# A change to a kernel

A Trainium2 kernel in raw Bass. Each change is traced through the code before it is run; then its result is given, and at the end why.

## The inputs

From the reference program:

~~~python
D_MODEL = 1024
BATCH = 1
SEQ = 256
DEPTH = 2
GLA_HEADS = 4
GLA_DK = 128
GLA_DV = 256
GLA_RANK = 16
GLA_TAU = 16.0
GLA_CHUNK = 64
DIL_PATTERN = ((128, 1), (512, 4), (2048, 16))
DIL_HEADS = 8
DIL_HD = 64
ROPE_THETA = 10000.0
N_EXPERTS = 16
N_GROUPS = 4
EXPERTS_PER_GROUP = N_EXPERTS // N_GROUPS
TOP_K = 2
D_FF = 1024
LN_EPS = 1e-5
RMS_EPS = 1e-6
DN_ALPHA = (2 * DEPTH) ** 0.25
DN_BETA = (8 * DEPTH) ** -0.25
NEG_INF = -1e30
GLA_QK_W = GLA_HEADS * GLA_DK
GLA_V_W = GLA_HEADS * GLA_DV
N_DIL = len(DIL_PATTERN)
DIL_GROUP_W = DIL_HEADS * DIL_HD
N_BRANCH = 2
SPLITS = (GLA_QK_W, GLA_QK_W, GLA_V_W, GLA_V_W, GLA_RANK,
          N_DIL * DIL_GROUP_W, N_DIL * DIL_GROUP_W, N_DIL * DIL_GROUP_W, N_BRANCH * D_MODEL)
V_BLOCKS = (2, 7)
D_IN = sum(SPLITS)
SPLIT_POINTS = tuple(sum(SPLITS[:i + 1]) for i in range(len(SPLITS) - 1))
kernel_name = "hybrid_gla_dilated_gated_moe_deepnorm"
_drawn_inputs = setup_inputs
def setup_inputs(seed: int = 0) -> dict:
    key = jax.random.key(seed)
    ks = jax.random.split(key, 20)
    f32 = jnp.float32
    def nrm(k, shape, scale):
        return jax.random.normal(k, shape, f32) * scale
    x = nrm(ks[0], (BATCH, SEQ, D_MODEL), 1.0)
    offset = jax.random.randint(ks[1], (BATCH, 1), 0, SEQ)
    positions = (offset + jnp.arange(SEQ)[None, :]).astype(jnp.int32)
    col_scale = jnp.concatenate([jnp.full((n,), DN_BETA if i in V_BLOCKS else 1.0, f32)
                                 for i, n in enumerate(SPLITS)])
    w_in = nrm(ks[2], (DEPTH, D_MODEL, D_IN), D_MODEL ** -0.5) * col_scale
    w_alpha_up = nrm(ks[3], (DEPTH, GLA_RANK, GLA_QK_W), GLA_RANK ** -0.5)
    b_alpha = nrm(ks[4], (DEPTH, GLA_QK_W), 0.1)
    gla_norm = 1.0 + nrm(ks[5], (DEPTH, GLA_V_W), 0.02)
    w_gla_o = nrm(ks[6], (DEPTH, GLA_V_W, D_MODEL), GLA_V_W ** -0.5)
    w_att_o = nrm(ks[7], (DEPTH, DIL_GROUP_W, D_MODEL), DIL_GROUP_W ** -0.5)
    w_out = nrm(ks[8], (DEPTH, D_MODEL, D_MODEL), D_MODEL ** -0.5 * DN_BETA)
    ln1_g = 1.0 + nrm(ks[9], (DEPTH, D_MODEL), 0.02)
    ln1_b = nrm(ks[10], (DEPTH, D_MODEL), 0.02)
    w_router = nrm(ks[11], (D_MODEL, N_EXPERTS), D_MODEL ** -0.5)
    b_router = nrm(ks[12], (N_EXPERTS,), 0.01)
    w_e_gate = nrm(ks[13], (DEPTH, N_EXPERTS, D_MODEL, D_FF), D_MODEL ** -0.5)
    w_e_up = nrm(ks[14], (DEPTH, N_EXPERTS, D_MODEL, D_FF), D_MODEL ** -0.5)
    w_e_down = nrm(ks[15], (DEPTH, N_EXPERTS, D_FF, D_MODEL), D_FF ** -0.5 * DN_BETA)
    ln2_g = 1.0 + nrm(ks[16], (DEPTH, D_MODEL), 0.02)
    ln2_b = nrm(ks[17], (DEPTH, D_MODEL), 0.02)
    return {"x": x, "positions": positions, "w_in": w_in, "w_alpha_up": w_alpha_up,
            "b_alpha": b_alpha, "gla_norm": gla_norm, "w_gla_o": w_gla_o, "w_att_o": w_att_o,
            "w_out": w_out, "ln1_g": ln1_g, "ln1_b": ln1_b, "w_router": w_router,
            "b_router": b_router, "w_e_gate": w_e_gate, "w_e_up": w_e_up, "w_e_down": w_e_down,
            "ln2_g": ln2_g, "ln2_b": ln2_b}
def setup_inputs(seed=0):
    import zlib
    import numpy as np
    out = dict(_drawn_inputs(seed))
    spreads = {}
    factors = {}
    for name, (base, spread) in spreads.items():
        noise = np.random.default_rng([zlib.crc32(name.encode()), seed]).standard_normal(out[name].shape)
        drawn = base * np.exp(spread * noise) if base else spread * noise
        out[name] = __import__('jax').numpy.asarray(drawn.astype(out[name].dtype))
    for name, factor in factors.items():
        out[name] = (out[name] * factor).astype(out[name].dtype)
    return out
~~~

## The kernel

This version passes the check below. Parts that the changes do not touch are left out, as marked.

~~~python
from contextlib import ExitStack
import numpy as np
import concourse.bass as bass
from concourse import mybir
F32 = mybir.dt.float32
F16 = mybir.dt.float16
I32 = mybir.dt.int32
U32 = mybir.dt.uint32
ALU = mybir.AluOpType
ACT = mybir.ActivationFunctionType
AX = mybir.AxisListType
P = 128
TOK = 256
TT = TOK // P
DM = 1024
KT = DM // P
DEPTH = 2
HEADS, DK, DV, RANK, TAU = 4, 128, 256, 16, 16.0
CHUNK = 64
NCH = TOK // CHUNK
GROUPS, AH, HD = 3, 8, 64
E, EG, SLOTS = 16, 4, 64
PAIRS = E // 2
FF = 1024
LN_EPS, RMS_EPS = 1e-5, 1e-6
ALPHA = float((2 * DEPTH) ** 0.25)
NEG = -1e30
A_COL = 2 * HEADS * DK + 2 * HEADS * DV
D_COL = A_COL + RANK
RING = 6
CW = 4096
FRONT_CHUNKS = 24
PAIR_CHUNKS = 12
FRONT_ROUNDS = FRONT_CHUNKS // RING
STAGES = 3
PAIR_ROUNDS = PAIR_CHUNKS // STAGES
W_SCALE, X_SCALE = 64.0, 16.0
UNSCALE = 1.0 / (W_SCALE * X_SCALE)
TWO_PI_A = 6.28125
TWO_PI_B = 0.0019350051879882812
TWO_PI_C = float(2 * np.pi - TWO_PI_A - TWO_PI_B)
ROUND = 12582912.0
CONST = {}
# ... lines 44 to 49 left out
CONST_W = _at
# ... lines 51 to 53 left out
    def put(name, v):
        t[:, CONST[name][0]:CONST[name][1]] = v
# ... lines 56 to 77 left out
class Plan:
    def __init__(self, steps):
        self.start, self.size, n = {}, {}, 0
        for name, k in steps:
            assert name not in self.start, name
            self.start[name], self.size[name] = n, k
            n += k
        self.total = n
    def of(self, base):
        return lambda name, k=None: base * self.total + (self.start[name] + (self.size[name] if k is None else k))
UNITS = [(qt, h) for qt in range(TT) for h in range(AH)]
PE_PLAN = Plan(
# ... lines 90 to 104 left out
ACT_PLAN = Plan(
# ... lines 106 to 113 left out
DVE_PLAN = Plan(
# ... lines 115 to 119 left out
    + [(f"yg{j}", 1) for j in range(4)] + [(f"ya{j}", 2) for j in range(4)]
    + [(f"mo{c}{t}", 1) for c in range(2) for t in range(TT)]
    + [("ln1a", 7), ("ln1r", 1), ("ln1n0", 3), ("ln1n1", 3), ("x1T0", 1), ("x1T1", 1), ("xacc", 1)]
    + [("logits", 3), ("gate", 19), ("rank", 2), ("passes", 4), ("x_lo", 1), ("ln2a", 7), ("ln2r", 1), ("ln2n0", 3), ("ln2n1", 3)])
GATHER = [(h, k, part) for h in range(2) for k in range(KT) for part in range(2)]
PE_PASS = Plan([(f"xg{h}{k}{i}", 1) for h, k, i in GATHER] + [(f"g{t}{c}", 1) for t in range(TT) for c in range(2)])
ACT_PASS = Plan([(f"xg{h}{k}{i}", 1) for h, k, i in GATHER[0::2]]
                + [(f"g{t}{c}", 1) for t in range(TT) for c in range(2)])
DVE_PASS = Plan([("S0", 1), ("S1", 1), ("gated", 2)] + [(f"xg{h}{k}{i}", 1) for h, k, i in GATHER[1::2]] + [("next", 1)])
PE_PAIR = Plan([("yT0", 1), ("yT1", 1)] + [(f"y{t}{c}", 1) for t in range(TT) for c in range(2)])
ACT_PAIR = Plan([("silu0", 1), ("hh0", 1), ("silu1", 1), ("yT0", 1), ("hh1", 1), ("yT1", 1), ("yn0", 1), ("yn1", 1)])
DVE_PAIR = Plan([("x", 1), ("h0", 1), ("hl0", 1), ("h1", 1), ("hl1", 1), ("G", 1)]
                + [(f"y{t}{c}", 1) for t in range(TT) for c in range(2)])
PAIR_ORDER = [("gate", 0), ("up", 0), ("gate", 1), ("down", 0), ("up", 1), ("down", 1)]
def build(nc, x, positions, w_in, w_alpha_up, b_alpha, gla_norm, w_gla_o, w_att_o, w_out, ln1_g, ln1_b,
          w_router, b_router, w_e_gate, w_e_up, w_e_down, ln2_g, ln2_b, constants, out):
    with ExitStack() as ctx:
        def sb(name, shape, dt=F32):
            return ctx.enter_context(nc.sbuf_tensor(name, shape, dt))
        def sem(name):
            return ctx.enter_context(nc.semaphore(name))
        ctx.enter_context(nc.allow_non_contiguous_dma("small strided parameter loads"))
        ring = sb("ring", [P, RING, CW])
        x_nat = sb("x_nat", [P, TT, DM])
        xacc = sb("xacc", [P, TT, DM])
# ... lines 145 to 158 left out
        G_pair = sb("G_pair", [P, TOK])
# ... lines 160 to 176 left out
        bank = ctx.enter_context(nc.psum_tensor("bank", [P, 8, 512], F32))
        def part(a, width, pattern=None, **kw):
            v = area[:, a:a + width]
            return v.rearrange(pattern, **kw) if pattern else v
# ... lines 181 to 204 left out
        S = part(8192, 1024).bitcast(F16).rearrange("p (t e s) -> p t e s", t=TT, e=E)
        x_pair = part(9216, 1024).bitcast(F16).rearrange("p (k i s) -> p k i s", k=KT, i=2)
        G = part(10240, 2048, "p (r t) -> p r t", r=PAIRS)
# ... lines 208 to 210 left out
        yT = part(14336, 1024, "p (m j s) -> p m j s", m=8, j=2)
        yn = part(15360, 1024)
        def const(name, rows=P):
            a, b = CONST[name]
            return cst[0:rows, a:b]
# ... lines 216 to 219 left out
        def halves(b):
            return bank[:, b, :].rearrange("p (c t) -> p c t", c=2)
# ... lines 222 to 228 left out
        hi_done = sem("hi_done")
        split_done = sem("split_done")
        expert_done = sem("expert_done")
        x_ready = sem("x_ready")
        zeroed = sem("zeroed")
        rope_done = sem("rope_tables")
        rope_act = sem("rope_tables_act")
        pe_done, act_done, dve_done = sem("pe_done"), sem("act_done"), sem("dve_done")
        pe_pass, act_pass, dve_pass = sem("pe_pass"), sem("act_pass"), sem("dve_pass")
        pe_pair, act_pair, dve_pair = sem("pe_pair"), sem("act_pair"), sem("dve_pair")
        out_done = sem("out_done")
        apart_sem = sem("apart")
        block = ctx.enter_context(nc.Block())
        def apart(eng):
            eng.sem_inc(apart_sem, 1)
        def pass_loop(eng, layer, body, passes_reg):
            before = eng.snap(passes_reg)
            eng.wait_ge(dve_done, DVE_PLAN.of(layer)("passes"))
            apart(eng)
            n = eng.value_load(passes_sb[0:1, 0:1], min_val=1, max_val=TOK // SLOTS)
            with eng.Fori(0, n) as p:
                body(before + p)
            eng.reg_add(passes_reg, passes_reg, n)
# ... lines 252 to 263 left out
        def _(sp):
            passes_reg = sp.alloc_register("sp_passes")
            sp.reg_mov(passes_reg, 0)
            sp.dma_start(x_nat[:, :, :], x[0, :, :].rearrange("(t p) d -> p t d", p=P)).then_inc(setup_landed, 16)
            sp.dma_start(cst[:, :], constants).then_inc(setup_landed, 16)
            with sp.Fori(0, DEPTH) as layer:
                used = sp.snap(passes_reg) * (PAIRS * PAIR_CHUNKS)
                for c, (w, col, width) in enumerate(front):
                    if c < STAGES:
                        sp.wait_ge(split_done, used + (c + 1))
                    elif c < RING:
                        sp.wait_ge(expert_done, used + (c - STAGES + 1))
                    else:
                        sp.wait_ge(chunk_done, layer * FRONT_CHUNKS + (c - RING + 1))
                    src = w[:, bass.ds(layer, 1), :, col:col + width].rearrange("p o k c -> p (o k) c")
                    dst = ring[:, c % RING, :].rearrange("p (k c) -> p k c", c=width)
                    sp.dma_start(dst, src).then_inc(landed[c % RING], 16)
                sp.wait_ge(chunk_done, layer * FRONT_CHUNKS + (FRONT_CHUNKS - STAGES))
                def experts(q):
                    with sp.Fori(0, PAIRS) as pair:
                        n1 = (q * PAIRS + pair) * PAIR_CHUNKS
                        for c in range(PAIR_CHUNKS):
                            kind, j = PAIR_ORDER[c // 2]
                            sp.wait_ge(split_done, n1 + (c + 1))
                            src = expert_v[kind][:, bass.ds(layer * E + pair * 2 + j, 1), :,
                                                 (c % 2) * 512:(c % 2) * 512 + 512].rearrange("p o k c -> p (o k) c")
                            sp.dma_start(ring[:, c % STAGES, :].rearrange("p (k c) -> p k c", c=512), src)\
                              .then_inc(landed[c % STAGES], 16)
                pass_loop(sp, layer, experts, passes_reg)
            sp.wait_ge(x_ready, DEPTH + 1)
            sp.dma_start(out[0, :, :].rearrange("(t p) d -> p t d", p=P), x_nat[:, :, :]).then_inc(out_done, 16)
            sp.wait_ge(out_done, 16)
        @block.gpsimd
        def _(pool):
            pool.dma_start(w_r[:, :, :], w_router.rearrange("(k p) e -> p k e", p=P)).then_inc(router_landed, 16)
            pool.dma_start(b_r[:, :], b_router.rearrange("(o e) -> o e", o=1).partition_broadcast(P)
                           .rearrange("a o e -> a (o e)")).then_inc(router_landed, 16)
            pool.dma_start(cos[:, :].bitcast(I32), positions[0:1, :].partition_broadcast(P)
                           .rearrange("a o e -> a (o e)")).then_inc(router_landed, 16)
            with pool.Fori(0, DEPTH) as layer:
                pool.wait_ge(x_ready, layer + 1)
                apart(pool)
                pool.dma_start(w_a[:, :, :], w_in_v[:, bass.ds(layer, 1), :, A_COL:A_COL + RANK]
                               .rearrange("p o k c -> p (o k) c")).then_inc(small_landed, 16)
                pool.dma_start(w_au[:, :], w_alpha_up[bass.ds(layer, 1), :, :].rearrange("o r c -> (o r) c"))\
                    .then_inc(small_landed, 16)
                pool.dma_start(b_al[:, :], b_alpha[bass.ds(layer, 1), :].rearrange("o (h p) -> p (o h)", p=P))\
                    .then_inc(small_landed, 16)
                pool.dma_start(gnorm[:, :], gla_norm[bass.ds(layer, 1), :].rearrange("o (h p) -> p (o h)", p=P))\
                    .then_inc(small_landed, 16)
                nc.gpsimd.memset(attm, 0.0).then_inc(zeroed, 1)
                pool.dma_start(lnp[:, 0, :], ln1_g[bass.ds(layer, 1), :].partition_broadcast(P)
                               .rearrange("a o e -> a (o e)")).then_inc(ln1_landed, 16)
                pool.dma_start(lnp[:, 1, :], ln1_b[bass.ds(layer, 1), :].partition_broadcast(P)
                               .rearrange("a o e -> a (o e)")).then_inc(ln1_landed, 16)
                pool.wait_ge(dve_done, DVE_PLAN.of(layer)("ln1n1"))
                apart(pool)
                pool.dma_start(lnp[:, 0, :], ln2_g[bass.ds(layer, 1), :].partition_broadcast(P)
                               .rearrange("a o e -> a (o e)")).then_inc(ln2_landed, 16)
                pool.dma_start(lnp[:, 1, :], ln2_b[bass.ds(layer, 1), :].partition_broadcast(P)
                               .rearrange("a o e -> a (o e)")).then_inc(ln2_landed, 16)
        @block.tensor
        def _(pe):
# ... lines 327 to 332 left out
            def transposes(b, sources):
                for i, s in enumerate(sources):
                    mm = pe.transpose(bank[:, b, i * P:(i + 1) * P], s, ident)
                return mm
            with pe.Fori(0, DEPTH) as layer:
                Pn, A, D = PE_PLAN.of(layer), ACT_PLAN.of(layer), DVE_PLAN.of(layer)
                expert_rounds = pe.snap(passes_reg) * (PAIRS * PAIR_ROUNDS)
                def arrived(c):
                    n = layer * FRONT_ROUNDS + (c // RING + 1)
                    if c % RING < STAGES:
                        n = n + expert_rounds
                    pe.wait_ge(landed[c % RING], n * 16)
                def wide(c, width=512):
                    return ring[:, c % RING, :].rearrange("p (k c) -> p k c", c=width)
                def features(b, half, w, col, rhs, kt=KT):
                    for k in range(kt):
                        mm = pe.matmul(bank[:, b, half * TOK:(half + 1) * TOK], w[:, k, col:col + P], rhs[:, k, :],
                                       start=(k == 0), stop=(k == kt - 1))
                    return mm
                def tokens(b, t, w, lhs):
                    for k in range(KT):
                        mm = pe.matmul(bank[:, b, :], lhs[:, k, t * P:(t + 1) * P], w[:, k, :],
                                       start=(k == 0), stop=(k == KT - 1))
                    return mm
# ... lines 357 to 565 left out
                pe.matmul(bank[:, 7, 2 * E:3 * E], ones, sel[:, 0, :], start=True, stop=False)
                pe.matmul(bank[:, 7, 2 * E:3 * E], ones, sel[:, 1, :], start=False, stop=True).then_inc(pe_done, 1)
                def experts(q):
                    AP_, DP = ACT_PASS.of(q), DVE_PASS.of(q)
                    pe.wait_ge(dve_done, D("x_lo"))
                    pe.wait_ge(dve_pass, DP("S1"))
                    last_a, last_d = [None] * 3, [None] * 4
                    na = nd = 0
                    for n, (hf, k, i) in enumerate(GATHER):
# ... lines 575 to 580 left out
                        else:
                            if last_d[nd % 4]:
                                pe.wait_ge(dve_pass, DP(last_d[nd % 4]))
                            b, last_d[nd % 4] = 4 + nd % 4, step
                            nd += 1
# ... lines 586 to 589 left out
                        mm.then_inc(pe_pass, 1)
                    pe.wait_ge(dve_pass, DP("gated"))
                    for t in range(TT):
                        for c in range(2):
                            pe.wait_ge(act_pass, AP_(last_a[na % 3]))
                            transposes(na % 3, [S_gated[:, t, 2 * r:2 * r + 2, :].rearrange("p e s -> p (e s)")
                                                for r in range(4 * c, 4 * c + 4)]).then_inc(pe_pass, 1)
                            last_a[na % 3] = f"g{t}{c}"
                            na += 1
                    pe.wait_ge(act_pass, AP_("g11"))
                    pe.wait_ge(dve_pass, DP("next"))
                    apart(pe)
                    with pe.Fori(0, PAIRS) as pair:
                        r = q * PAIRS + pair
                        AR, DR = ACT_PAIR.of(r), DVE_PAIR.of(r)
                        pe.wait_ge(dve_pair, DR("x"))
                        for c in range(PAIR_CHUNKS):
                            kind, j = PAIR_ORDER[c // 2]
                            b = {"gate": 4, "up": 5, "down": 6}[kind]
                            if c % 2 == 0:
                                if kind == "gate" and j == 1:
                                    pe.wait_ge(act_pair, AR("silu0"))
                                if kind == "down":
                                    pe.wait_ge(dve_pair, DR(f"hl{j}"))
                                    if j == 1:
                                        pe.wait_ge(act_pair, AR("yT0"))
                                if kind == "up" and j == 1:
                                    pe.wait_ge(dve_pair, DR("h0"))
                            pe.wait_ge(split_done, r * PAIR_CHUNKS + (c + 1 + STAGES))
                            w = parts16[c % STAGES]
                            for m in range(4):
                                mo = (c % 2) * 4 + m
                                for k in range(KT):
                                    for n, (wi, xi) in enumerate(((0, 0), (0, 1), (1, 0))):
                                        if kind == "down":
                                            rhs = h16[:, j, xi, k * SLOTS:(k + 1) * SLOTS]
                                        else:
                                            rhs = x_pair[:, k, xi, j * SLOTS:(j + 1) * SLOTS]
                                        mm = pe.matmul(bank[:, b, mo * SLOTS:(mo + 1) * SLOTS],
                                                       w[:, wi, k, m * P:(m + 1) * P], rhs,
                                                       start=(k == 0 and n == 0), stop=(k == KT - 1 and n == 2))
                            mm.then_inc(expert_done, 1)
                        pe.wait_ge(act_pair, AR("yT1"))
                        for c in range(2):
                            transposes([7, 0][c], [yT[:, m, :, :].rearrange("p j s -> p (j s)")
                                                   for m in range(4 * c, 4 * c + 4)]).then_inc(pe_pair, 1)
                        pe.wait_ge(act_pair, AR("yn1"))
                        pe.wait_ge(dve_pair, DR("G"))
                        for t in range(TT):
                            for c in range(2):
                                pe.matmul(bank[:, [1, 2, 3, 7][2 * t + c], :], G_pair[:, t * P:(t + 1) * P],
                                          yn[:, c * 512:(c + 1) * 512], start=True, stop=True).then_inc(pe_pair, 1)
                pass_loop(pe, layer, experts, passes_reg)
        @block.scalar
        def _(act):
            passes_reg = act.alloc_register("act_passes")
            act.reg_mov(passes_reg, 0)
            act.wait_ge(rope_done, 8)
            act.activation(sin[:, :], area[:, 0:TOK], ACT.Sin).then_inc(rope_act, 1)
            act.activation(area[:, 256:512], area[:, 0:TOK], ACT.Abs).then_inc(rope_act, 1)
            act.wait_ge(rope_act, 2)
            act.activation(cos[:, :], area[:, 256:512], ACT.Sin, bias=const("half_pi"), scale=-1.0).then_inc(rope_act, 1)
            with act.Fori(0, DEPTH) as layer:
                Pn, A, D = PE_PLAN.of(layer), ACT_PLAN.of(layer), DVE_PLAN.of(layer)
                def quads(b):
                    return bank[:, b, :].rearrange("p (k t) -> p k t", k=4)
                act.wait_ge(x_ready, layer + 1)
                for t in range(TT):
                    act.wait_ge(pe_done, Pn(f"xT{t}0"))
                    act.activation(xT[:, 0:4, t * P:(t + 1) * P], quads(t), ACT.Copy).then_inc(act_done, 1)
                act.wait_ge(pe_done, Pn("a"))
                act.activation(aT[:, :], bank[0:RANK, 2, 0:TOK], ACT.Copy).then_inc(act_done, 1)
                for h in range(HEADS):
                    act.wait_ge(pe_done, Pn(f"z{h // 2}"))
# ... lines 664 to 667 left out
                act.wait_ge(act_done, A("soft", 1))
                act.activation(lb, lb, ACT.Exp, scale=-1.0).then_inc(act_done, 1)
                act.wait_ge(act_done, A("soft", 2))
                act.activation(lb, lb, ACT.Ln, bias=ones[:, 0:1]).then_inc(act_done, 1)
                act.wait_ge(dve_done, D("scan"))
                act.activation(q_t, lb, ACT.Exp, scale=1.0 / TAU).then_inc(act_done, 1)
                act.activation(k_t, lb, ACT.Exp, scale=-1.0 / TAU).then_inc(act_done, 1)
                act.activation(zb, zb, ACT.Exp, scale=1.0 / TAU).then_inc(act_done, 1)
                n = 0
                for c in range(2):
                    for t in range(TT):
                        act.wait_ge(pe_done, Pn(f"v{c}{t}"))
                        act.activation(v_g[:, t, c * 512:(c + 1) * 512], bank[:, n % 3, :], ACT.Copy).then_inc(act_done, 1)
                        n += 1
                for j in range(4):
# ... lines 683 to 685 left out
                for t in range(TT):
                    act.wait_ge(pe_done, Pn(f"ks{t}"))
                    act.activation(ks_n[:, t, :, :], quads(n % 3), ACT.Copy).then_inc(act_done, 1)
                    n += 1
                for h in range(HEADS):
# ... lines 691 to 695 left out
                for i in range(12):
                    act.wait_ge(pe_done, Pn(f"raw{i}"))
                    if i >= 2:
                        act.wait_ge(dve_done, D(f"rope{i - 2}"))
                    act.activation(raw[:, i % 2, :, :], halves(i % 2), ACT.Copy).then_inc(act_done, 1)
                n = 0
                for g in range(GROUPS):
                    for t in range(TT):
                        act.wait_ge(pe_done, Pn(f"vd{g}{t}"))
                        act.activation(v_d[:, t, g * 512:(g + 1) * 512], bank[:, n % 3, :], ACT.Copy).then_inc(act_done, 1)
                        n += 1
                for i in range(17):
                    if i < 16:
                        w = 3 * (UNITS[i][0] + 1) * P
                        act.wait_ge(dve_done, D(f"sc{i}"))
                        act.activation(prob[:, i % 2, 0:w], prob[:, i % 2, 0:w], ACT.Exp, bias=ntop[:, i:i + 1],
                                       scale=HD ** -0.5, accum_out=psum_l[:, i:i + 1]).then_inc(act_done, 1)
                    if i >= 1:
                        u = i - 1
# ... lines 715 to 721 left out
                for qt in range(TT):
                    act.wait_ge(pe_done, Pn(f"at{qt}"))
                    act.activation(attT[:, :, qt * P:(qt + 1) * P], quads(n % 3), ACT.Copy).then_inc(act_done, 1)
                    n += 1
                for j in range(8):
# ... lines 727 to 731 left out
                for t in range(TT):
                    act.wait_ge(pe_done, Pn(f"x1T{t}0"))
                    act.activation(xT[:, 0:4, t * P:(t + 1) * P], quads(t), ACT.Copy).then_inc(act_done, 1)
                act.wait_ge(dve_done, D("logits"))
                act.activation(e_t[:, :, :], e_t[:, :, :], ACT.Exp).then_inc(act_done, 1)
                act.activation(x16[:, 0, :, :], x_nat[:, :, :], ACT.Copy, scale=X_SCALE).then_inc(act_done, 1)
                def experts(q):
                    PP = PE_PASS.of(q)
                    for n, (hf, k, i) in enumerate(GATHER[0::2]):
                        act.wait_ge(pe_pass, PP(f"xg{hf}{k}{i}"))
                        act.activation(xg[:, k, i, hf * 512:(hf + 1) * 512], bank[:, n % 3, :], ACT.Copy)\
                            .then_inc(act_pass, 1)
                    n = len(GATHER) // 2
                    for t in range(TT):
                        for c in range(2):
                            act.wait_ge(pe_pass, PP(f"g{t}{c}"))
                            act.activation(G[:, 4 * c:4 * c + 4, t * P:(t + 1) * P], quads(n % 3), ACT.Copy)\
                                .then_inc(act_pass, 1)
                            n += 1
                    with act.Fori(0, PAIRS) as pair:
                        r = q * PAIRS + pair
                        n0 = r * PAIR_CHUNKS
                        PR, DR = PE_PAIR.of(r), DVE_PAIR.of(r)
                        def high(c):
                            act.wait_ge(landed[c % STAGES],
                                        ((layer + 1) * FRONT_ROUNDS + r * PAIR_ROUNDS + (c // STAGES + 1)) * 16)
                            act.wait_ge(expert_done, n0 + (c + 1))
                            act.activation(parts16[c % STAGES][:, 0, :, :],
                                           ring[:, c % STAGES, :].rearrange("p (k c) -> p k c", c=512), ACT.Copy,
                                           scale=W_SCALE).then_inc(hi_done, 1)
                        def used(kind, j):
                            act.wait_ge(expert_done, n0 + (2 * PAIR_ORDER.index((kind, j)) + 2 + STAGES))
                        def silu(j):
                            used("gate", j)
                            act.activation(hid[:, j, :], bank[:, 4, :], ACT.Silu, scale=UNSCALE).then_inc(act_pair, 1)
                        def high_h(j):
                            act.wait_ge(dve_pair, DR(f"h{j}"))
                            act.activation(h16[:, j, 0, :], hid[:, j, :], ACT.Copy).then_inc(act_pair, 1)
                        def y_out(j):
                            used("down", j)
                            act.activation(yT[:, :, j, :], bank[:, 6, :].rearrange("p (m s) -> p m s", m=8), ACT.Copy,
                                           scale=UNSCALE).then_inc(act_pair, 1)
                        for c in range(4):
                            high(c)
                        silu(0)
                        high(4)
                        high(5)
                        high_h(0)
                        high(6)
                        high(7)
                        silu(1)
                        high(8)
                        high(9)
                        y_out(0)
                        high(10)
                        high(11)
                        high_h(1)
                        y_out(1)
                        for c in range(2):
                            act.wait_ge(pe_pair, PR(f"yT{c}"))
                            act.activation(yn[:, c * 512:(c + 1) * 512], bank[:, [7, 0][c], :], ACT.Copy)\
                                .then_inc(act_pair, 1)
                pass_loop(act, layer, experts, passes_reg)
                act.wait_ge(dve_done, D("ln2a"))
                act.activation(rstd[:, :], rstd[:, :], ACT.Sqrt).then_inc(act_done, 1)
        @block.vector
        def _(dve):
            V = nc.vector
            passes_reg = dve.alloc_register("dve_passes")
            dve.reg_mov(passes_reg, 0)
            dve.wait_ge(setup_landed, 32)
# ... lines 803 to 807 left out
            dve.wait_ge(rope_done, 2)
            V.tensor_scalar(turns, ang, float(1 / (2 * np.pi)), ROUND, ALU.mult, ALU.add).then_inc(rope_done, 1)
            dve.wait_ge(rope_done, 3)
            V.tensor_scalar(turns, turns, -ROUND, None, ALU.add).then_inc(rope_done, 1)
            for i, c in enumerate((TWO_PI_A, TWO_PI_B, TWO_PI_C)):
                dve.wait_ge(rope_done, 4 + i)
# ... lines 814 to 819 left out
            with dve.Fori(0, DEPTH) as layer:
                Pn, A, D = PE_PLAN.of(layer), ACT_PLAN.of(layer), DVE_PLAN.of(layer)
                def quads(b):
                    return bank[:, b, :].rearrange("p (k t) -> p k t", k=4)
                def own(step, n=None):
                    dve.wait_ge(dve_done, D(step, n))
# ... lines 826 to 861 left out
                for c in range(NCH - 1):
                    for j in range(2):
# ... lines 864 to 866 left out
                        else:
                            own(f"upd{c - 1}{j}")
                            for i in range(2):
                                h = 2 * j + i
                                V.scalar_tensor_tensor(out=state[:, c, h, :], in0=state[:, c - 1, h, :],
                                                       scalar=dec[:, h, c:c + 1], in1=bank[:, 6 + j, i * DV:(i + 1) * DV],
                                                       op0=ALU.mult, op1=ALU.add).then_inc(dve_done, 1)
                dve.wait_ge(act_done, A("r3"))
                dve.wait_ge(small_landed, (layer + 1) * 64)
# ... lines 876 to 881 left out
                for j in range(2):
                    dve.wait_ge(pe_done, Pn(f"ss{j}"))
                    V.tensor_scalar(rms[:, 2 * j:2 * j + 2, :], halves(3 if j == 0 else 2), 1.0 / DV, RMS_EPS,
                                    ALU.mult, ALU.add).then_inc(dve_done, 1)
                for j in range(2):
                    dve.wait_ge(act_done, A(f"rms{j}"))
# ... lines 888 to 904 left out
                def attention_out(qt):
                    dve.wait_ge(act_done, A(f"ex{8 * qt + 7}"))
                    V.reciprocal(rl[:, 8 * qt:8 * qt + 8], psum_l[:, 8 * qt:8 * qt + 8]).then_inc(dve_done, 1)
                    dve.wait_ge(pe_done, Pn(f"pv{8 * qt + 7}"))
                    own(f"an{qt}", 1)
                    V.tensor_tensor(att_n[:, qt, :].rearrange("p (h e) -> p h e", h=AH),
                                    bank[:, 3, :].rearrange("p (h e) -> p h e", h=AH),
                                    rl[:, 8 * qt:8 * qt + 8].unsqueeze(2).to_broadcast([P, AH, HD]), ALU.mult)\
                        .then_inc(dve_done, 1)
# ... lines 914 to 950 left out
                def layer_norm(w, src, params_landed, last_sem):
                    for t in range(TT):
                        for c in range(2):
                            V.bn_stats(stats[:, t, c, :], src[:, t, c * 512:(c + 1) * 512]).then_inc(dve_done, 1)
                    own(w + "a", 4)
                    apart(dve)
                    for t in range(TT):
                        V.bn_aggr(mv[:, t, :], stats[:, t, :, :].rearrange("p c s -> p (c s)")).then_inc(dve_done, 1)
                    own(w + "a", 6)
                    V.tensor_scalar(rstd[:, :], mv[:, :, 1], LN_EPS, None, ALU.add).then_inc(dve_done, 1)
                    dve.wait_ge(act_done, A(w))
                    V.reciprocal(rstd[:, :], rstd[:, :]).then_inc(dve_done, 1)
                    own(w + "r")
                    dve.wait_ge(params_landed, (layer + 1) * 32)
                    for t in range(TT):
                        xv = x_nat[:, t, :]
                        V.tensor_scalar(xv, src[:, t, :], mv[:, t, 0:1], rstd[:, t:t + 1], ALU.subtract, ALU.mult)\
                            .then_inc(dve_done, 1)
                        own(f"{w}n{t}", 1)
                        V.tensor_tensor(xv, xv, lnp[:, 0, :], ALU.mult).then_inc(dve_done, 1)
                        own(f"{w}n{t}", 2)
                        V.tensor_tensor(xv, xv, lnp[:, 1, :], ALU.add).then_inc(dve_done, 1)
                own("mo11")
                layer_norm("ln1", x_nat, ln1_landed, None)
                for t in range(TT):
                    dve.wait_ge(pe_done, Pn(f"x1T{t}1"))
                    V.tensor_copy(xT[:, 4:8, t * P:(t + 1) * P], quads(4 + t)).then_inc(dve_done, 1)
                V.tensor_scalar(xacc[:, :, :], x_nat[:, :, :], ALPHA, None, ALU.mult).then_inc(dve_done, 1)
                two_b = two[:, 0:2].unsqueeze(2).to_broadcast([P, TT, E])
                dve.wait_ge(pe_done, Pn("logits"))
                V.tensor_tensor(e_t[:, :, :], bank[:, 6, 0:TT * E].rearrange("p (t e) -> p t e", t=TT),
                                b_r[:, :].unsqueeze(1).to_broadcast([P, TT, E]), ALU.add).then_inc(dve_done, 1)
                own("logits", 1)
                V.tensor_reduce(two[:, 0:2], e_t[:, :, :], AX.X, ALU.max).then_inc(dve_done, 1)
# ... lines 985 to 989 left out
                def gate_step(ins):
                    ins.then_inc(dve_done, 1)
                def places(v, groups):
                    v4 = v.rearrange("p (g i) -> p g i", i=EG)
                    first = v4.unsqueeze(3).to_broadcast([P, groups, EG, EG])
                    other = v4.unsqueeze(2).to_broadcast([P, groups, EG, EG])
                    a = cmp_a[:, 0:groups * 16].rearrange("p (g i j) -> p g i j", i=EG, j=EG)
                    b = cmp_b[:, 0:groups * 16].rearrange("p (g i j) -> p g i j", i=EG, j=EG)
                    return first, other, a, b
                sel_f = sel[:, :, :].rearrange("p t e -> p (t e)")
                rk_f = rk[:, :, :].rearrange("p t e -> p (t e)")
                for v, groups, dst, limit, base in ((e_f, 8, rk_f, 1.5, 0), (g_s[:, :], 2, g_r[:, :], 0.5, 8)):
# ... lines 1002 to 1011 left out
                    af = cmp_a[:, 0:groups * 16]
                    V.tensor_tensor(af, af, cmp_b[:, 0:groups * 16], ALU.add).then_inc(dve_done, 1)
                    own("gate", base + 4)
                    V.tensor_reduce(dst, af.rearrange("p (c j) -> p c j", j=EG), AX.X, ALU.add).then_inc(dve_done, 1)
                    own("gate", base + 5)
                    V.tensor_scalar(dst, dst, limit, None, ALU.is_lt).then_inc(dve_done, 1)
# ... lines 1018 to 1029 left out
                own("gate", 16)
                V.tensor_reduce(two[:, 2:4], e_t[:, :, :], AX.X, ALU.add).then_inc(dve_done, 1)
                own("gate", 17)
                V.reciprocal(two[:, 0:2], two[:, 2:4]).then_inc(dve_done, 1)
# ... lines 1034 to 1036 left out
                V.scalar_tensor_tensor(out=pm[:, :, :], in0=bank[:, 7, 0:TT * E].rearrange("p (t e) -> p t e", t=TT),
                                       scalar=1.0, in1=sel[:, :, :], op0=ALU.add, op1=ALU.mult).then_inc(dve_done, 1)
                own("rank", 1)
                V.tensor_scalar(pm[:, :, :], pm[:, :, :], -1.0, None, ALU.add).then_inc(dve_done, 1)
                V.tensor_reduce(lim[:, 0:1], bank[0:1, 7, 2 * E:3 * E], AX.X, ALU.max).then_inc(dve_done, 1)
                own("passes", 1)
                V.tensor_scalar(lim[:, 1:4], const("limits", 1), lim[:, 0:1], None, ALU.is_lt).then_inc(dve_done, 1)
                own("passes", 2)
                V.tensor_reduce(lim[:, 0:1], lim[:, 1:4], AX.X, ALU.add).then_inc(dve_done, 1)
                own("passes", 3)
                V.tensor_scalar(passes_sb[:, :], lim[:, 0:1], 1.0, None, ALU.add).then_inc(dve_done, 1)
                dve.wait_ge(act_done, A("x_hi"))
                V.scalar_tensor_tensor(out=x16[:, 1, :, :], in0=x_nat[:, :, :], scalar=X_SCALE, in1=x16[:, 0, :, :],
                                       op0=ALU.mult, op1=ALU.subtract).then_inc(dve_done, 1)
                def experts(q):
                    PP, DP = PE_PASS.of(q), DVE_PASS.of(q)
                    for t in range(TT):
                        V.tensor_tensor(S[:, t, :, :], const("slot").unsqueeze(1).to_broadcast([P, E, SLOTS]),
                                        pm[:, t, :].unsqueeze(2).to_broadcast([P, E, SLOTS]), ALU.is_equal)\
                            .then_inc(dve_pass, 1)
                    dve.wait_ge(dve_pass, DP("S1"))
                    for t in range(TT):
                        V.tensor_tensor(S_gated[:, t, :, :], S[:, t, :, :],
                                        comb[:, t, :].unsqueeze(2).to_broadcast([P, E, SLOTS]), ALU.mult)\
                            .then_inc(dve_pass, 1)
                    for n, (hf, k, i) in enumerate(GATHER[1::2]):
                        dve.wait_ge(pe_pass, PP(f"xg{hf}{k}{i}"))
                        V.tensor_copy(xg[:, k, i, hf * 512:(hf + 1) * 512], bank[:, 4 + n % 4, :]).then_inc(dve_pass, 1)
                    V.tensor_scalar(pm[:, :, :], pm[:, :, :], float(-SLOTS), None, ALU.add).then_inc(dve_pass, 1)
                    dve.wait_ge(act_pass, ACT_PASS.of(q)("g11"))
                    dve.wait_ge(dve_pass, DP("next"))
                    apart(dve)
                    with dve.Fori(0, PAIRS) as pair:
                        r = q * PAIRS + pair
                        n0 = r * PAIR_CHUNKS
                        PR, AR, DR = PE_PAIR.of(r), ACT_PAIR.of(r), DVE_PAIR.of(r)
                        def low(c):
                            dve.wait_ge(hi_done, n0 + (c + 1))
                            w = parts16[c % STAGES]
                            V.scalar_tensor_tensor(out=w[:, 1, :, :],
                                                   in0=ring[:, c % STAGES, :].rearrange("p (k c) -> p k c", c=512),
                                                   scalar=W_SCALE, in1=w[:, 0, :, :], op0=ALU.mult,
                                                   op1=ALU.subtract).then_inc(split_done, 1)
                        def hidden(j):
                            dve.wait_ge(expert_done, n0 + (2 * PAIR_ORDER.index(("up", j)) + 2 + STAGES))
                            dve.wait_ge(act_pair, AR(f"silu{j}"))
                            V.scalar_tensor_tensor(out=hid[:, j, :], in0=bank[:, 5, :], scalar=UNSCALE * X_SCALE,
                                                   in1=hid[:, j, :], op0=ALU.mult, op1=ALU.mult).then_inc(dve_pair, 1)
                        def low_h(j):
                            dve.wait_ge(act_pair, AR(f"hh{j}"))
                            V.tensor_tensor(h16[:, j, 1, :], hid[:, j, :], h16[:, j, 0, :], ALU.subtract)\
                                .then_inc(dve_pair, 1)
                        V.tensor_copy(x_pair.rearrange("p k i s -> p (k i) s"),
                                      xg.rearrange("p k i s -> p (k i) s")[:, :, bass.ds(pair * (2 * SLOTS), 2 * SLOTS)])\
                            .then_inc(dve_pair, 1)
                        for c in range(5):
                            low(c)
                        hidden(0)
                        low(5)
                        low_h(0)
                        for c in range(6, 11):
                            low(c)
                        hidden(1)
                        low(11)
                        low_h(1)
                        V.tensor_copy(G_pair[:, :], G[:, bass.ds(pair, 1), :].rearrange("p o t -> p (o t)"))\
                            .then_inc(dve_pair, 1)
                        dve.wait_ge(dve_pair, DR("G"))
                        for t in range(TT):
                            for c in range(2):
                                dve.wait_ge(pe_pair, PR(f"y{t}{c}"))
                                xv = xacc[:, t, c * 512:(c + 1) * 512]
                                V.tensor_tensor(xv, xv, bank[:, [1, 2, 3, 7][2 * t + c], :], ALU.add)\
                                    .then_inc(dve_pair, 1)
                    dve.wait_ge(dve_pair, DVE_PAIR.of(q * PAIRS + (PAIRS - 1))("y11"))
                    apart(dve)
                pass_loop(dve, layer, experts, passes_reg)
                layer_norm("ln2", xacc, ln2_landed, None)
                own("ln2n1")
                V.memset(stats[:, :, :, :], 0.0).then_inc(x_ready, 1)
_INS = ["x", "positions", "w_in", "w_alpha_up", "b_alpha", "gla_norm", "w_gla_o", "w_att_o", "w_out", "ln1_g", "ln1_b",
        "w_router", "b_router", "w_e_gate", "w_e_up", "w_e_down", "ln2_g", "ln2_b"]
def kernel(**inputs):
    import concourse.bacc as bacc
# ... lines 1121 to 1123 left out
    for name in _INS + ["constants"]:
        a = constant_table() if name == "constants" else np.ascontiguousarray(inputs[name])
        arrays[f"in_{name}"] = a
        args.append(nc.dram_tensor(f"in_{name}", a.shape, mybir.dt.from_np(a.dtype), kind="ExternalInput").ap())
    out = nc.dram_tensor("out_0", (1, TOK, DM), F32, kind="ExternalOutput").ap()
# ... lines 1129 to 1132 left out
~~~

## The check

Each version is built for the chip and then run in the instruction-level simulator with its race detector on. The run must end, and the outputs must be finite and agree with the reference within bounds. A version can fail by a data race, a semaphore race, a deadlock, NaN or inf, wrong values, a read of memory that it has not written, or a refusal by the build. The simulator fills memory that was never written with NaN and refuses most reads of bytes that still belong to an earlier tile.

## Change 1, to the kernel above

~~~diff
--- before.py
+++ after.py
@@ -126,10 +126,11 @@
 ACT_PASS = Plan([(f"xg{h}{k}{i}", 1) for h, k, i in GATHER[0::2]]
                 + [(f"g{t}{c}", 1) for t in range(TT) for c in range(2)])
 DVE_PASS = Plan([("S0", 1), ("S1", 1), ("gated", 2)] + [(f"xg{h}{k}{i}", 1) for h, k, i in GATHER[1::2]] + [("next", 1)])
-PE_PAIR = Plan([("yT0", 1), ("yT1", 1)] + [(f"y{t}{c}", 1) for t in range(TT) for c in range(2)])
-ACT_PAIR = Plan([("silu0", 1), ("hh0", 1), ("silu1", 1), ("yT0", 1), ("hh1", 1), ("yT1", 1), ("yn0", 1), ("yn1", 1)])
-DVE_PAIR = Plan([("x", 1), ("h0", 1), ("hl0", 1), ("h1", 1), ("hl1", 1), ("G", 1)]
-                + [(f"y{t}{c}", 1) for t in range(TT) for c in range(2)])
+ACT_PAIR = Plan([("silu0", 1), ("hh0", 1), ("silu1", 1), ("yT0", 1), ("hh1", 1)])
+DVE_PAIR = Plan([("x", 1), ("h0", 1), ("hl0", 1), ("h1", 1), ("hl1", 1)])
+PE_TAIL = Plan([("yT0", 1), ("yT1", 1)] + [(f"y{t}{c}", 1) for t in range(TT) for c in range(2)])
+ACT_TAIL = Plan([("yT1", 1), ("yn0", 1), ("yn1", 1)])
+DVE_TAIL = Plan([("G", 1)] + [(f"y{t}{c}", 1) for t in range(TT) for c in range(2)])
 PAIR_ORDER = [("gate", 0), ("up", 0), ("gate", 1), ("down", 0), ("up", 1), ("down", 1)]
 def build(nc, x, positions, w_in, w_alpha_up, b_alpha, gla_norm, w_gla_o, w_att_o, w_out, ln1_g, ln1_b,
           w_router, b_router, w_e_gate, w_e_up, w_e_down, ln2_g, ln2_b, constants, out):
@@ -235,7 +236,8 @@
         rope_act = sem("rope_tables_act")
         pe_done, act_done, dve_done = sem("pe_done"), sem("act_done"), sem("dve_done")
         pe_pass, act_pass, dve_pass = sem("pe_pass"), sem("act_pass"), sem("dve_pass")
-        pe_pair, act_pair, dve_pair = sem("pe_pair"), sem("act_pair"), sem("dve_pair")
+        act_pair, dve_pair = sem("act_pair"), sem("dve_pair")
+        pe_tail, act_tail, dve_tail = sem("pe_tail"), sem("act_tail"), sem("dve_tail")
         out_done = sem("out_done")
         apart_sem = sem("apart")
         block = ctx.enter_context(nc.Block())
@@ -599,8 +601,21 @@
                     pe.wait_ge(act_pass, AP_("g11"))
                     pe.wait_ge(dve_pass, DP("next"))
                     apart(pe)
+                    def y_to_slots(tail):
+                        pe.wait_ge(act_tail, ACT_TAIL.of(tail)("yT1"))
+                        for c in range(2):
+                            transposes([7, 0][c], [yT[:, m, :, :].rearrange("p j s -> p (j s)")
+                                                   for m in range(4 * c, 4 * c + 4)]).then_inc(pe_tail, 1)
+                    def scatter(tail):
+                        pe.wait_ge(act_tail, ACT_TAIL.of(tail)("yn1"))
+                        pe.wait_ge(dve_tail, DVE_TAIL.of(tail)("G"))
+                        for t in range(TT):
+                            for c in range(2):
+                                pe.matmul(bank[:, [1, 2, 3, 7][2 * t + c], :], G_pair[:, t * P:(t + 1) * P],
+                                          yn[:, c * 512:(c + 1) * 512], start=True, stop=True).then_inc(pe_tail, 1)
                     with pe.Fori(0, PAIRS) as pair:
                         r = q * PAIRS + pair
+                        tail = q * (PAIRS + 1) + pair
                         AR, DR = ACT_PAIR.of(r), DVE_PAIR.of(r)
                         pe.wait_ge(dve_pair, DR("x"))
                         for c in range(PAIR_CHUNKS):
@@ -629,16 +644,13 @@
                                                        w[:, wi, k, m * P:(m + 1) * P], rhs,
                                                        start=(k == 0 and n == 0), stop=(k == KT - 1 and n == 2))
                             mm.then_inc(expert_done, 1)
-                        pe.wait_ge(act_pair, AR("yT1"))
-                        for c in range(2):
-                            transposes([7, 0][c], [yT[:, m, :, :].rearrange("p j s -> p (j s)")
-                                                   for m in range(4 * c, 4 * c + 4)]).then_inc(pe_pair, 1)
-                        pe.wait_ge(act_pair, AR("yn1"))
-                        pe.wait_ge(dve_pair, DR("G"))
-                        for t in range(TT):
-                            for c in range(2):
-                                pe.matmul(bank[:, [1, 2, 3, 7][2 * t + c], :], G_pair[:, t * P:(t + 1) * P],
-                                          yn[:, c * 512:(c + 1) * 512], start=True, stop=True).then_inc(pe_pair, 1)
+                            if c == 1:
+                                y_to_slots(tail)
+                            if c == 2:
+                                scatter(tail)
+                    last = q * (PAIRS + 1) + PAIRS
+                    y_to_slots(last)
+                    scatter(last)
                 pass_loop(pe, layer, experts, passes_reg)
         @block.scalar
         def _(act):
@@ -748,10 +760,20 @@
                             act.activation(G[:, 4 * c:4 * c + 4, t * P:(t + 1) * P], quads(n % 3), ACT.Copy)\
                                 .then_inc(act_pass, 1)
                             n += 1
+                    def y_out(done, j, signal):
+                        act.wait_ge(expert_done, done)
+                        act.activation(yT[:, :, j, :], bank[:, 6, :].rearrange("p (m s) -> p m s", m=8), ACT.Copy,
+                                       scale=UNSCALE).then_inc(signal, 1)
+                    def slots_out(tail):
+                        for c in range(2):
+                            act.wait_ge(pe_tail, PE_TAIL.of(tail)(f"yT{c}"))
+                            act.activation(yn[:, c * 512:(c + 1) * 512], bank[:, [7, 0][c], :], ACT.Copy)\
+                                .then_inc(act_tail, 1)
                     with act.Fori(0, PAIRS) as pair:
                         r = q * PAIRS + pair
                         n0 = r * PAIR_CHUNKS
-                        PR, DR = PE_PAIR.of(r), DVE_PAIR.of(r)
+                        tail = q * (PAIRS + 1) + pair
+                        DR = DVE_PAIR.of(r)
                         def high(c):
                             act.wait_ge(landed[c % STAGES],
                                         ((layer + 1) * FRONT_ROUNDS + r * PAIR_ROUNDS + (c // STAGES + 1)) * 16)
@@ -767,12 +789,12 @@
                         def high_h(j):
                             act.wait_ge(dve_pair, DR(f"h{j}"))
                             act.activation(h16[:, j, 0, :], hid[:, j, :], ACT.Copy).then_inc(act_pair, 1)
-                        def y_out(j):
-                            used("down", j)
-                            act.activation(yT[:, :, j, :], bank[:, 6, :].rearrange("p (m s) -> p m s", m=8), ACT.Copy,
-                                           scale=UNSCALE).then_inc(act_pair, 1)
-                        for c in range(4):
+                        for c in range(2):
                             high(c)
+                        y_out(n0 + STAGES, 1, act_tail)
+                        high(2)
+                        slots_out(tail)
+                        high(3)
                         silu(0)
                         high(4)
                         high(5)
@@ -782,15 +804,12 @@
                         silu(1)
                         high(8)
                         high(9)
-                        y_out(0)
+                        y_out(n0 + (2 * PAIR_ORDER.index(("down", 0)) + 2 + STAGES), 0, act_pair)
                         high(10)
                         high(11)
                         high_h(1)
-                        y_out(1)
-                        for c in range(2):
-                            act.wait_ge(pe_pair, PR(f"yT{c}"))
-                            act.activation(yn[:, c * 512:(c + 1) * 512], bank[:, [7, 0][c], :], ACT.Copy)\
-                                .then_inc(act_pair, 1)
+                    y_out((q * PAIRS + PAIRS) * PAIR_CHUNKS + STAGES, 1, act_tail)
+                    slots_out(q * (PAIRS + 1) + PAIRS)
                 pass_loop(act, layer, experts, passes_reg)
                 act.wait_ge(dve_done, D("ln2a"))
                 act.activation(rstd[:, :], rstd[:, :], ACT.Sqrt).then_inc(act_done, 1)
@@ -1063,13 +1082,22 @@
                         dve.wait_ge(pe_pass, PP(f"xg{hf}{k}{i}"))
                         V.tensor_copy(xg[:, k, i, hf * 512:(hf + 1) * 512], bank[:, 4 + n % 4, :]).then_inc(dve_pass, 1)
                     V.tensor_scalar(pm[:, :, :], pm[:, :, :], float(-SLOTS), None, ALU.add).then_inc(dve_pass, 1)
+                    V.memset(G_pair[:, :], 0.0).then_inc(dve_tail, 1)
+                    def add_y(tail):
+                        for t in range(TT):
+                            for c in range(2):
+                                dve.wait_ge(pe_tail, PE_TAIL.of(tail)(f"y{t}{c}"))
+                                xv = xacc[:, t, c * 512:(c + 1) * 512]
+                                V.tensor_tensor(xv, xv, bank[:, [1, 2, 3, 7][2 * t + c], :], ALU.add)\
+                                    .then_inc(dve_tail, 1)
                     dve.wait_ge(act_pass, ACT_PASS.of(q)("g11"))
                     dve.wait_ge(dve_pass, DP("next"))
                     apart(dve)
                     with dve.Fori(0, PAIRS) as pair:
                         r = q * PAIRS + pair
                         n0 = r * PAIR_CHUNKS
-                        PR, AR, DR = PE_PAIR.of(r), ACT_PAIR.of(r), DVE_PAIR.of(r)
+                        tail = q * (PAIRS + 1) + pair
+                        AR, DR = ACT_PAIR.of(r), DVE_PAIR.of(r)
                         def low(c):
                             dve.wait_ge(hi_done, n0 + (c + 1))
                             w = parts16[c % STAGES]
@@ -1094,21 +1122,17 @@
                         hidden(0)
                         low(5)
                         low_h(0)
+                        add_y(tail)
+                        V.tensor_copy(G_pair[:, :], G[:, bass.ds(pair, 1), :].rearrange("p o t -> p (o t)"))\
+                            .then_inc(dve_tail, 1)
                         for c in range(6, 11):
                             low(c)
                         hidden(1)
                         low(11)
                         low_h(1)
-                        V.tensor_copy(G_pair[:, :], G[:, bass.ds(pair, 1), :].rearrange("p o t -> p (o t)"))\
-                            .then_inc(dve_pair, 1)
-                        dve.wait_ge(dve_pair, DR("G"))
-                        for t in range(TT):
-                            for c in range(2):
-                                dve.wait_ge(pe_pair, PR(f"y{t}{c}"))
-                                xv = xacc[:, t, c * 512:(c + 1) * 512]
-                                V.tensor_tensor(xv, xv, bank[:, [1, 2, 3, 7][2 * t + c], :], ALU.add)\
-                                    .then_inc(dve_pair, 1)
-                    dve.wait_ge(dve_pair, DVE_PAIR.of(q * PAIRS + (PAIRS - 1))("y11"))
+                    last = q * (PAIRS + 1) + PAIRS
+                    add_y(last)
+                    dve.wait_ge(dve_tail, DVE_TAIL.of(last)("y11"))
                     apart(dve)
                 pass_loop(dve, layer, experts, passes_reg)
                 layer_norm("ln2", xacc, ln2_landed, None)
~~~

### Trace

1. The diff, hunk by hunk.
   - Plans: the old pair plans are cut to `ACT_PAIR` (5) and `DVE_PAIR` (5). New are `PE_TAIL` (6), `ACT_TAIL` (3) and `DVE_TAIL` (5).
   - Semaphores: `pe_pair` goes; `pe_tail`, `act_tail` and `dve_tail` arrive.
   - PE: `y_to_slots` (reads `yT`, writes banks 7 and 0) moves after chunk 1 of the next pair. `scatter` (`G_pair`, `yn`, banks 1, 2, 3, 7) moves after chunk 2. Both run once more after the loop.
   - ACT: `y_out(…, 1, act_tail)` runs after `high(1)` and `slots_out` after `high(2)`, with one more of each after the loop.
   - DVE: `G_pair` gets a memset before the loop. `add_y(tail)` and the `G_pair` copy move after `low_h(0)`, and one `add_y(last)` follows the loop.

2. Counts per pass, with tail = 9q + pair and last = 9q + 8.
   - DVE: 1 memset, 8 × (4 adds + 1 copy), 4 adds = 45 = 9 × 5. `G` of tail 0 is the memset at value 1. The copy in pair 0 brings 6 = `DVE_TAIL.of(1)("G")`.
   - ACT: 9 × (1 + 2) = 27 = 9 × 3. PE: 9 × (2 + 4) = 54 = 9 × 6.
   - Pass 1 starts at tail 9, so the counts continue.
   - Pair counts: ACT issues silu0, hh0, silu1, yT0, hh1; DVE issues x, h0, hl0, h1, hl1. Both match their plans.

3. Does some engine block another? Pair 0, first pass: `expert_done` and `split_done` carry a base of 3, as `+ STAGES` and the front loads show.
   - ACT does `high(0)`, `high(1)`, then `y_out` at `n0 + 3`, met at once, then `high(2)`.
   - DVE does x, low 0 to 2. PE does chunks 0 and 1, passes `act_tail` 1, transposes, and runs chunk 2, whose split needs only `high(2)`, issued before `slots_out`.
   - `slots_out` needs `pe_tail` 1 and 2, which are there. PE's `scatter` needs `act_tail` 3 and `dve_tail` 1, both reached.
   - `high(3)` needs `expert_done` 4. DVE then does low 3 and 4, hidden 0, low 5, `low_h(0)`, and `add_y` with PE already past `scatter`.
   - A middle pair, r = 3: `y_out` needs 36 + 3, which PE reaches without anything from pair 3. The last: `(8q + 8) * 12 + 3` is reached after pair 7. No cycle.

4. Does `yT` get overwritten early? ACT writes half 0 after `high(9)`, by which time `slots_out` has waited for both transposes. Half 1 is written in the next pair, later still. The RAW on both halves is covered by `act_tail` yT1: half 0 completes earlier on ACT, and PE itself waited for `act_pair` yT0 before down 1. Closed.

5. Does `yn` get overwritten under the previous scatter? `slots_out(tail+1)` first waits for `yT0`, value 6·(tail+1)+1, which counts all four previous y matmuls. Closed. `G_pair` is rewritten only after `add_y` waited on `y11`; closed as well.

6. Old waits removed: which accesses did `yn1` and `y11` cover?
   - Bank 4, next gate 0 against silu 1: down 1 waits for hl1, and DVE waited for silu1 before h1. Bank 5: hidden 1 precedes hl1. Bank 6: next down 0 comes after PE's `act_tail` yT1.
   - `x_pair`, DVE copy against PE reads: hidden 1 waited for all ten chunks through up 1; down chunks read `h16`.
   - `hid`: silu 0 of the next pair follows ACT's wait on h1, beyond hl0. Silu 1 follows next h0, beyond hl1.
   - `h16`: its next writers follow next-pair gate/up chunks, hence the old down chunks.
   - `xacc`: each scatter waits for a `G` count that includes the prior four adds, and DVE waits on that scatter. Same-engine RAW is therefore covered.

7. Banks. Bank 0 for the next transposes: PE waited for yn1 in the previous scatter. Banks 1, 2, 3: the new `scatter` waits for `G`, which counts the adds. Bank 7 is written earlier, by `y_to_slots(tail+1)`, whose own waits are `act_tail` and, before it, next `dve_pair` x and `split_done`. Does that cover the `dve_tail` add that reads bank 7? The add is issued before low 6 to 11 and before next x. The Trainium skill describes the VectorE queue as strict FIFO. The later x completion thus implies the add is done; a different semaphore carries it. Closed on in-order completion, with a small reserve.

8. The first tail of a pass is a dummy. ACT reads bank 6: the gather filled all 512 columns, and ACT waited for PE's g11, after the gather. Values are finite. Does DVE still read bank 6 then? Its copy n = 14 has no ordering before ACT's `y_out`. Both are reads, so no data can change, yet the Trainium skill counts simultaneous ScalarE and VectorE reads of one bank as a collision. Between them stand four ACT copies of G and two `high` calls of 4096 elements per partition, while DVE has only a few copies left. Overlap in time is implausible, but a strictly order-based bank check could object.

9. The dummy also reads `yT` half 0, columns in 14336 to 15360 of `area`, before any `y_out(…, 0)` in the first pass. `G_pair` is zero, so finite junk adds 0, but NaN would spread. Who wrote those columns earlier lies in the omitted views around lines 181 to 210. `area` is shared across phases that fill large tensors. Even fp16 pairs of finite values viewed as fp32 cannot form NaN or inf, because a full exponent field would need an fp16 exponent of all ones. Whether all of those bytes were written in layer 0 is open. Later passes hold finite values there too.

10. Pass and layer ends. `dve.wait_ge(dve_tail, … "y11")` precedes the next pass's S0 and ln2, so `xacc` is complete and banks 1, 2 and 7 are free before PE passes `S1`. `G_pair` memset of the next pass follows it too. ACT's rewrite of G follows PE's wait on `gated`, after DVE's last G copy. Memset of SBUF on DVE is legal; `PR` has no remaining user in the printed lines.

11. Weighing: counts, waits and buffer lifetimes hold on every printed path. The riskiest new access is the dummy's read of `yT` half 0, neutralised by `V.memset(G_pair[:, :], 0.0)` if its bytes are finite. Next come the bank 6 read pair and bank 7's reuse. The forecast is a pass, with NaN from unwritten `area` bytes or a bank conflict as the remaining doubts.

Verdict before the run: it passes the check (chance of passing: 73 in 100).

### Result

The version failed with a data race.

~~~text
PsumBankConflict: PSUM bank conflict (core 0): Activation READ(bank) and the earlier DVE READ(bank) both use PSUM bank 6, partitions 0-31, and nothing orders them: the earlier instruction is DVE instruction #219 and engine Activation is only synchronized with DVE instructions through #216.
Prior Instruction I-5061 : DVE TensorCopy wait:S[pe_pass]>=R[DVE_tmp_5058] out=[dt.float16@area_set+13824:[[32768, 128], [1, 512]]] in=[dt.float32@bank_set+3072:[[4096, 128], [1, 512]]]  update:S[dve_pass]++1
Current Instruction I-4048 : ACT Activation wait:S[expert_done]>=R[Activation_tmp_4045] out=[dt.float32@area_set+14400:[[16384, 128], [128, 8], [1, 64]]] in=[dt.float32@bank_set+3072:[[4096, 128], [1, 512]], 0, 0.0009765625, 0] func=ActivationFunctionType.Copy  update:S[act_tail]++1
~~~

## Trying a fix

Step 8 found it: `y_out(n0 + STAGES, 1, act_tail)` in pair 0 reads bank 6 after DVE's copy n = 14 (#219), while Activation is ordered only through DVE #216. ACT must wait for `dve_pass` at `next` once per pass, before its pair loop.

~~~diff
--- before.py
+++ after.py
@@ -770,4 +770,6 @@
                             act.activation(yn[:, c * 512:(c + 1) * 512], bank[:, [7, 0][c], :], ACT.Copy)\
                                 .then_inc(act_tail, 1)
+                    act.wait_ge(dve_pass, DVE_PASS.of(q)("next"))
+                    apart(act)
                     with act.Fori(0, PAIRS) as pair:
                         r = q * PAIRS + pair
~~~

The `next` increment follows every DVE gather copy, so the dummy read of bank 6 is ordered after them. DVE reaches `next` without anything from the pair loop, so no cycle or count changes. PE already waits for `next` before it rewrites banks 7 and 0. The remaining risks are the dummy's read of `yT` half 0 and the reuse of bank 7. A pass is likelier than not. Chance of passing: 77 in 100.

The patched version passed the check.

The run confirms that one wait at `next` per pass removes the bank 6 conflict in the simulator; the patched version was not run on a chip. It cures the fault and keeps the dummy tail and the pipelining. Its cost is that ACT can no longer start its pair loop before DVE's last gather copies and the `pm` update. The part of `apart(act)` was not tested alone.

## Why change 1 failed

The Trainium skill's PSUM page decides the case: two engines' reads of one bank and quadrant conflict. Before the change ACT's first bank 6 read in a pass waited for down chunks, which PE issued after `pe.wait_ge(dve_pass, DP("next"))`. On a chip simultaneous reads raise an error and can return wrong data; the G copies and two long `high` calls make overlap unlikely, so harm there is unclear.

The trace in hindsight. Step 8 found the exact pair: "Its copy n = 14 has no ordering before ACT's `y_out`". Its "Both are reads, so no data can change" is false for what the readers receive: the skill's PSUM page reports wrong data from colliding reads. It then said "Overlap in time is implausible" and judged a missing order by durations. The race detector asks whether a wait orders the two accesses, so two `high` calls in between count for nothing.

Step 11 ranked this below the `yT` bytes, claimed that counts, waits and buffer lifetimes "hold on every printed path" although step 8 had found an order missing, and forecast a pass. The printed lines settled it: `n0 + STAGES` is met on entry, and PE's `next` wait stands after the g11 transposes that ACT follows.

The bank 7 lines of step 7 and the dummy read of step 9 are unchanged in the patched version, and the passing run reported neither a conflict nor NaN. The views through which earlier code wrote the `yT` half 0 bytes are in left-out lines, so the printed code alone does not settle that doubt.

To carry over. When a software-pipelined loop gains a dummy first trip, check that its waits, already met on entry, still order its PSUM accesses after every other engine's last access to the same bank and quadrant, reads included. Do not let elapsed time stand in for a wait.
